# A change to a kernel

A Trainium2 kernel in Tile. Each change is traced through the code before it is run; then its result is given, and at the end why.

## The inputs

From the reference program:

~~~python
D_MODEL = 1024
BATCH = 1
SEQ = 256
DEPTH = 2
GRID_W = 64
CTX_LEN = 256
CHUNK = 64
CONV_K = 7
EPS = 1e-6
F32 = jnp.float32
M_HEADS = 16
M_HEAD_DIM = 64
M_INNER = M_HEADS * M_HEAD_DIM
M_GROUPS = 2
M_STATE = 128
M_CONV_DIM = M_INNER + 2 * M_GROUPS * M_STATE
M_IN = M_INNER + M_CONV_DIM + 2 * M_HEADS
R_HEADS = 16
R_HEAD_DIM = 64
R_W = R_HEADS * R_HEAD_DIM
R_DECAY_LORA = 64
R_AAA_LORA = 64
R_GATE_LORA = 160
R_IN = 3 * R_W + 2 * R_DECAY_LORA + 2 * R_AAA_LORA + R_GATE_LORA
R_GN_EPS = 64e-5
G_HEADS = 8
G_HEAD_DIM = 128
G_W = G_HEADS * G_HEAD_DIM
G_IN = 4 * G_W + 4 * G_HEADS
R_OFF = M_IN
G_OFF = R_OFF + R_IN
GATE_OFF = G_OFF + G_IN
N_IN = GATE_OFF + 3 * D_MODEL
D_FF = 4 * D_MODEL
kernel_name = 'hybrid_ssd_rwkv7_gdn_prefix_dit'
_first_inputs = setup_inputs
_narrow_inputs = setup_inputs
~~~

## The kernel

This version passes the check below. Parts that the changes do not touch are left out, as marked.

~~~python
import math
from contextlib import ExitStack
import concourse.bass as bass
import concourse.tile as tile
from concourse import mybir
from concourse.masks import make_identity
F32 = mybir.dt.float32
F32R = mybir.dt.float32r
AF = mybir.ActivationFunctionType
ALU = mybir.AluOpType
AX = mybir.AxisListType
D = 1024
T = 512
NL = 2
# ... lines 15 to 17 left out
GATE_OFF = 10208
# ... lines 19 to 21 left out
def weave(*parts):
    live = [[g, n, 0] for g, n in parts]
    while live:
        p = min(live, key=lambda e: (e[2] + 0.5) / e[1])
        p[2] += 1
        try:
            next(p[0])
        except StopIteration:
            live.remove(p)
            continue
        yield
def drain(g):
    for _ in g:
        pass
class Hybrid:
    def __init__(self, tc, ins, out, dbg=None):
        self.tc, self.nc, self.ins, self.out, self.dbg = tc, tc.nc, ins, out, dbg
# ... lines 39 to 41 left out
    def pool(self, name, bufs=1, space=None):
# ... lines 43 to 46 left out
    def act(self, out, in_, func, bias=0.0, scale=1.0, **kw):
        return self.nc.scalar.activation(out, in_, func, bias=bias, scale=scale, **kw)
    def tt(self, out, a, b, op=ALU.mult, eng=None):
        return (eng or self.nc.vector).tensor_tensor(out=out, in0=a, in1=b, op=op)
    def ts(self, out, a, s1, op0=ALU.mult, s2=None, op1=None, eng=None):
        e = eng or self.nc.vector
        if op1 is None:
            return e.tensor_scalar(out=out, in0=a, scalar1=s1, scalar2=None, op0=op0)
        return e.tensor_scalar(out=out, in0=a, scalar1=s1, scalar2=s2, op0=op0, op1=op1)
    def stt(self, out, a, s, b, op0=ALU.mult, op1=ALU.mult):
        return self.nc.vector.scalar_tensor_tensor(out=out, in0=a, scalar=s, in1=b, op0=op0, op1=op1)
    def mm(self, out, lhsT, rhs, start=True, stop=True, **kw):
        return self.nc.tensor.matmul(out, lhsT, rhs, start=start, stop=stop, **kw)
    def tr(self, out, in_):
        p = in_.shape[0]
        return self.nc.tensor.transpose(out, in_, self.ident[:p, :p])
    def dma(self, out, in_):
        return self.nc.sync.dma_start(out=out, in_=in_)
    def load(self, out, in_):
        return self.nc.sync.dma_start(out=out, in_=in_)
    def gen(self, shape=None, name="gen"):
        return self.ps.tile(shape or [128, 512], F32, tag="gen", name=name)
    def ggen(self, shape, name):
        return self.sp.tile(shape, F32, tag="ggen", name=name, bufs=1)
    def mmt(self, name="mm"):
        return self.mp.tile([128, T], F32, tag="mm", name=name)
# ... lines 73 to 77 left out
        self.tt(out, in_, e, ALU.pow, eng=self.nc.gpsimd)
    def consts(self, sp):
        nc, cp = self.nc, self.cp
        self.ident = cp.tile([128, 128], F32, name="ident")
# ... lines 82 to 85 left out
        gp = nc.gpsimd
# ... lines 87 to 91 left out
        self.mmask = cp.tile([128, 64], F32, name="mmask")
# ... lines 93 to 123 left out
        rows = sp.tile([128, 128], F32, name="crows")
        I = self.ins
        for li in range(NL):
# ... lines 127 to 129 left out
        ps = self.gen([128, 128], "bps")
# ... lines 131 to 136 left out
    def wblock(self, src, n=128, eng=None):
# ... lines 138 to 140 left out
            raw = self.wp.tile([128, kk, n], F32, tag="wraw", name="wraw", bufs=self.raw_bufs)
# ... lines 142 to 145 left out
    def split(self, pool, raw, shape, tag, eng=None):
# ... lines 147 to 149 left out
        self.tt(lo, raw, hi.bitcast(F32), ALU.subtract, eng=eng)
        return hi, lo
    def gemm(self, ps, w, a, t0=0, t1=T, m=128):
        ahi, alo = a
        n = 0
        for k, (whi, wlo) in enumerate(w):
# ... lines 156 to 158 left out
    def proj(self, li, col, m=128, t0=0, eng=None):
        w = self.wblock(self.ins["w_in"][li][:, col : col + m], m, eng)
        ps = self.mmt("pj")
        self.gemm(ps[0:m, t0:], w, self.h, t0, T, m)
        return ps
    def cond(self, p):
# ... lines 165 to 167 left out
        rows = p.tile([16, 128], F32, name="crw")
# ... lines 169 to 173 left out
        self.act(t, raw, AF.Tanh, scale=0.5)
# ... lines 175 to 178 left out
    def ada(self, li, blocks, pool):
# ... lines 180 to 183 left out
        for b in blocks:
# ... lines 185 to 192 left out
            S = pool.tile([128, 128], F32, tag="adaS", name="adaS", bufs=2)
# ... lines 194 to 200 left out
    def token_rms(self, x, pool, t0, n=1.0 / D):
        nc = self.nc
        acc = self.gen(name="nacc")
        for k in range(8):
            sq = pool.tile([128, T], F32, tag="nsq", name="nsq", bufs=3)
# ... lines 206 to 224 left out
    def norm_h(self, li, which, x, pool, t0=0, perm=False, rb=None):
# ... lines 226 to 229 left out
        B = mt[:, 3 * which]
        hhi = self.hp.tile([128, 8, T], F32R, tag="hhi", name="hhi")
        hlo = self.hp.tile([128, 8, T], F32R, tag="hlo", name="hlo")
        if rb is None:
            rb = self.token_rms(x, pool, t0)
        for k in range(8):
            t = pool.tile([128, T], F32, tag="nt", name="nt", bufs=3)
            for m, a in ((1, 0), (0, 256)):
# ... lines 238 to 241 left out
                src, hi, lo = t[:, sl], hhi[:, k, sl], hlo[:, k, sl]
                if perm and m == 0:
                    src = src.rearrange("p (r c) -> p c r", r=4)
# ... lines 245 to 249 left out
    def params(self, li, pp):
        nc, I = self.nc, self.ins
        pt = self.lp.tile([128, 4, 128], F32, name="ptab")
        rows = pp.tile([128, 4, 128], F32, name="prows")
        nc.gpsimd.memset(rows, 0.0)
        self.pc = {}
# ... lines 256 to 278 left out
        ps = self.gen(name="pps")
# ... lines 280 to 295 left out
    def scalars(self, li, sp):
        nc, I = self.nc, self.ins
# ... lines 298 to 301 left out
        with nc.allow_non_contiguous_dma(reason="a few columns"):
# ... lines 303 to 311 left out
        ps = self.mmt("sps")
# ... lines 313 to 328 left out
        self.act(e, e, AF.Exp, scale=-1.0)
# ... lines 330 to 365 left out
        last = sp.tile([64, 8], F32, name="slast")
# ... lines 367 to 384 left out
        for R, tk in ((R1, self.tokA), (R2, self.tokB)):
# ... lines 386 to 393 left out
        self.csM = lp.tile([128, 8, 16], F32, name="csM")
        self.dtM = lp.tile([128, 8, 16], F32, name="dtM")
        self.wM = lp.tile([128, 8, 16], F32, name="wM")
        for R, tk in ((cs[0:64], self.csM), (dt, self.dtM), (el, self.wM)):
            pt = self.gen(name="spm")
            for c in range(8):
                dup = sp.tile([64, 2, 64], F32, tag="sdup", name="sdup", bufs=2)
# ... lines 401 to 409 left out
    def shift_mix(self, ps, ti, out, m=128, t0=0):
        nc = self.nc
        s0 = t0 // 256
        u = self.rp.tile([128, 2, 258], F32, tag="smu", name="smu")
# ... lines 414 to 416 left out
        if isinstance(out, list):
            parts = [(out[s], ps[0:m, 256 * s : 256 * s + 256], u[0:m, s, 0:256]) for s in range(s0, 2)]
        else:
            o = out[0:m, t0:].rearrange("p (s t) -> p s t", s=2 - s0)
            parts = [(o, ps[0:m, t0:].rearrange("p (s t) -> p s t", s=2 - s0), u[0:m, s0:, 0:256])]
# ... lines 422 to 427 left out
    def rwkv_lora(self, li, gp):
        nc, I = self.nc, self.ins
        f = lambda ap: ap.bitcast(F32)
        a, b = slice(0, 64), slice(64, 128)
        LS = []
        gt = lambda: gp.tile([128, T], F32, tag="gt", name="gt")
        for i in range(2):
# ... lines 435 to 439 left out
            S = gp.tile([128, 2, T], F32R, tag=f"LS{i}", name="LS")
# ... lines 441 to 446 left out
        for hp in range(8):
# ... lines 448 to 463 left out
    def rwkv_gates(self, li, gp):
        nc, I = self.nc, self.ins
        t0 = 256 if li == NL - 1 else 0
# ... lines 467 to 508 left out
        Y = pool.tile([128, 8, 32], F32, tag="invY", name="invY", bufs=2 if tag == "rO" else 1)
# ... lines 510 to 522 left out
    def rwkv_proj(self, li, hp):
        nc, I, rp = self.nc, self.ins, self.rp
        last = li == NL - 1
        R = {}
        tiles = lambda tag: [rp.tile([128, 256], F32, tag=tag, name=tag, bufs=3) for _ in range(2)]
        for nm, i in (("k", 1), ("v", 2), ("r", 0)):
# ... lines 529 to 533 left out
            if nm == "k":
                R["kkn"] = kx = tiles("kkn")
                ps = self.gen([128, 4, 2], "kss")
                for q in range(2):
                    sq = rp.tile([128, 256], F32, tag="t3", name="ksq")
# ... lines 539 to 557 left out
    def rwkv_prep(self, li, hp, q):
        nc, rp = self.nc, self.rp
        skip = q == 0 and li == NL - 1
# ... lines 561 to 567 left out
        S = {}
        cs = rp.tile([128, 2, 256], F32, tag="rcs", name="rcs")
# ... lines 570 to 581 left out
        PP = rp.tile([128, 2, 8, 33], F32, tag="PP", name="PP")
# ... lines 583 to 588 left out
        self.act(PI, PP, AF.Exp, scale=HALF_W)
        self.act(PP, PP, AF.Exp, scale=-HALF_W)
# ... lines 591 to 596 left out
        S.update(W=W, PC=PC)
        for e in range(2):
            p = slice(64 * e, 64 * e + 64)
            eng = nc.gpsimd if e else None
# ... lines 601 to 641 left out
        if not skip:
# ... lines 643 to 645 left out
            pb = self.gen([128, 256], "bon")
# ... lines 647 to 666 left out
    def rwkv_inv(self, S, q, U):
# ... lines 668 to 679 left out
        XT = rp.tile([128, 8, 32], F32, tag="XT", name="XT", bufs=2)
# ... lines 681 to 685 left out
    def rwkv_scan(self, li, hp, q, S, Unext):
        nc, rp = self.nc, self.rp
        skip = q == 0 and li == NL - 1
        U, W, KT, XT, PC = S["U"], S["W"], S["KT"], S["XT"], S["PC"]
        sl = slice(256 * q, 256 * q + 256)
        A = [self.sp.tile([128, 512], F32, tag="sc", name=f"rA{d}") for d in range(2)]
        for s in range(8):
            cc = (s, 7 - s)
            for d in range(2):
# ... lines 695 to 699 left out
                Z = rp.tile([128, 64], F32, tag="Z", name="Z", bufs=2)
# ... lines 701 to 736 left out
        gT = rp.tile([128, 256], F32, tag="gT", name="gT")
# ... lines 738 to 744 left out
        self.ts(st[:, 0], st[:, 0], 1.0 / 64)
        self.tt(y, y, st[:, 0].unsqueeze(2).to_broadcast([128, 4, 64]), ALU.subtract)
        ys = rp.tile([128, 4, 64], F32, tag="ryT", name="rys")
        self.act(ys, y, AF.Square)
        nc.vector.tensor_reduce(out=st[:, 1], in_=ys, axis=AX.X, op=ALU.add)
        self.ts(st[:, 1], st[:, 1], 1.0 / 64, ALU.mult, 64e-5, ALU.add)
        self.rsqrt(st[:, 2], st[:, 1], 4)
        self.tt(y, y, st[:, 2].unsqueeze(2).to_broadcast([128, 4, 64]))
        yield
        py = self.gen([128, 256], "ryT")
        for j in range(2):
            self.tr(py[:, 128 * j : 128 * j + 128], yf[:, 128 * j : 128 * j + 128])
        yT = rp.tile([128, 256], F32, tag="ryT", name="ryT")
        self.act(yT, py, AF.Identity, bias=self.pc["r_ln_b"][:, hp : hp + 1], scale=self.pc["r_ln_g"][:, hp : hp + 1])
        self.tt(yT, yT, S["bT"], ALU.add, eng=nc.gpsimd)
        self.tt(yT, yT, gT, eng=nc.gpsimd)
        self.dma(self.yD[li][1][128 * hp : 128 * hp + 128, sl], yT)
        yield
    def rwkv_chain(self, li):
        units = [(hp, q) for hp in range(8) for q in range(2)]
        n = len(units)
# ... lines 766 to 770 left out
        yield from self.rwkv_proj(li, 0)
        for i in range(n + 2):
            parts = []
            if 1 <= i <= n:
                hp, q = units[i - 1]
                inv = self.rwkv_inv(St[i - 1], q, Us[q])
                next(inv)
            if i >= 2:
                hp, q = units[i - 2]
                parts.append((self.rwkv_scan(li, hp, q, St[i - 2], Us[1]), self.N_RS))
            if 1 <= i <= n:
                parts.append((inv, self.N_RI))
            if i < n:
                hp, q = units[i]
                parts.append((self.rwkv_prep(li, hp, q), self.N_RA))
                if q == 1 and hp < 7:
                    parts.append((self.rwkv_proj(li, hp + 1), self.N_RP))
            yield from weave(*parts)
            if i < n:
                St[i] = self.S1
    def conv(self, ps, w, b, out, pool, t0=0):
        nc, n_act = self.nc, self.n_act
        s0 = t0 // 256
        ns = 2 - s0
        x = pool.tile([128, 2, 262], F32, tag="cin", name="cin")
        nc.gpsimd.memset(x[:, s0:, 0:3], 0.0)
        nc.gpsimd.memset(x[:, s0:, 259:262], 0.0)
        nc.scalar.copy(x[:, s0:, 3:259], ps[:, t0:].rearrange("p (s t) -> p s t", s=ns))
        xs = lambda k: x[:, s0:, k : k + 256]
        pa = None
        for i in range(n_act):
            pi = pool.tile([128, 2, 256], F32, tag="cpr", name="cpr", bufs=2)
            if i or b is None:
                self.act(pi[:, s0:], xs(6 - i), AF.Copy, scale=w(6 - i))
            else:
                self.act(pi[:, s0:], xs(6 - i), AF.Identity, bias=b, scale=w(6 - i))
            if i:
                self.tt(pa, pa, pi[:, s0:], ALU.add, eng=nc.gpsimd)
            else:
                pa = pi[:, s0:]
        acc = pa
        for k in range(0, 7 - n_act):
            self.stt(acc, xs(k), w(k), acc, ALU.mult, ALU.add)
        self.act(xs(0), acc, AF.Tanh)
        self.stt(out[:, t0:].rearrange("p (s t) -> p s t", s=ns), xs(0), 1.0, acc, ALU.add, ALU.mult)
    def zsilu(self, li, col, out, t0, pool):
        ps = self.proj(li, col, 128, t0)
        t = pool.tile([128, T], F32, tag="cpr", name="zt", bufs=2)
        self.act(t[:, t0:], ps[:, t0:], AF.Tanh, scale=0.5)
        self.stt(out[:, t0:], t[:, t0:], 1.0, ps[:, t0:], ALU.add, ALU.mult)
    def gdn_conv(self, li, ti, dst, a=0):
        ps = self.proj(li, G_OFF + 128 * ti, 128, a)
        yield
        self.conv(ps, lambda k: self.gconv_col(k, ti), None, dst, self.gp, a)
        yield
    def gdn_ss(self, x, a, tag, bufs=1):
        gp = self.gp
        ps = self.ggen([128, 4], "gss")
        sq = gp.tile([128, T], F32, tag="gsq", name="gsq")
        self.act(sq[:, a:], x[:, a:], AF.Square)
        for j in range(a // 128, 4):
            self.mm(ps[:, j : j + 1], sq[:, 128 * j : 128 * j + 128], self.ones[:, 0:1])
        se = gp.tile([128, 4], F32, tag=tag, name=tag, bufs=bufs)
        self.ts(se[:, a // 128 :], ps[:, a // 128 :], EPS, ALU.add)
        return se
    N_GA = 24
    def gdn_prep(self, li, h):
        nc, gp = self.nc, self.gp
        t0 = 256 if li == NL - 1 else 0
        j0 = t0 // 128
        KQ = gp.tile([128, 2, T], F32, tag="KQ", name="KQ", bufs=2)
# ... lines 842 to 844 left out
        bb = lambda ap, n: ap.unsqueeze(2).to_broadcast([128, ap.shape[1], n])
        E = gp.tile([128, 2, 4, 64], F32, tag="gE", name="gE", bufs=2)
        E2 = gp.tile([128, 4, 64], F32, tag="gE2", name="gE2")
        for hf in range(2):
            src = self.csG[li][hf, 16 + h : 64 : 32].rearrange("d t l -> d (t l)").unsqueeze(0).to_broadcast([64, 2, 256])
            self.load(E[64 * hf : 64 * hf + 64].rearrange("p d t l -> p d (t l)"), src)
        yield from self.gdn_conv(li, 8 + h, KQ[:, 0])
        for d in range(2):
            ct = bb(self.tokA[:, :, row(d)], 64)
            if d == 1:
                self.tt(E2, E[:, d], ct, ALU.max)
                self.tt(E2, ct, E2, ALU.subtract)
            self.tt(E[:, d], E[:, d], ct, ALU.min)
            self.tt(E[:, d], E[:, d], ct, ALU.subtract)
        self.act(E, E, AF.Exp)
        self.act(E2, E2, AF.Exp)
# ... lines 861 to 869 left out
        self.ts(ncc, cc, -1.0)
        yield
        pg = self.ggen([128, 4, 64], "ggr")
        for c in range(8):
            o = slice(64 * (c % 2), 64 * (c % 2) + 64)
            kc = KQ[:, 0, 64 * c : 64 * c + 64]
            self.mm(pg[o, c // 2], kc, kc)
        Mt = gp.tile([128, 2, 4, 64], F32, tag="gMt", name="gMt")
        for d in range(2):
            self.tt(Mt[:, d], pg, E2 if d else E[:, 0])
# ... lines 880 to 889 left out
        def rest():
            yield from self.gdn_conv(li, h, KQ[:, 1], t0)
            sq = self.gdn_ss(KQ[:, 1], t0, "gsk")
            self.rsqrt(qs[:, j0:], sq[:, j0:], 4 - j0)
            self.ts(qs[:, j0:], qs[:, j0:], 128.0**-0.5)
            for d in range(2):
                ed = E[:, d, j0:]
                self.tt(ed, ed, self.gmask[:, d].unsqueeze(1).to_broadcast([128, 4 - j0, 64]), eng=nc.gpsimd)
            yield
            pg = self.ggen([128, 4, 64], "ggr")
            for c in range(t0 // 64, 8):
                o = slice(64 * (c % 2), 64 * (c % 2) + 64)
# ... lines 902 to 915 left out
        XT = self.gXT[h % 2]
# ... lines 917 to 946 left out
    N_GB = 4
    def gdn_prep2(self, li, h):
        nc, gp = self.nc, self.gp
        t0 = 256 if li == NL - 1 else 0
        KQ, V = self.G
# ... lines 952 to 959 left out
        KE = gp.tile([128, 2, 4, 128], F32, tag="gKE", name="gKE")
# ... lines 961 to 965 left out
        self.Gs.update(nv=nv, KE=KE, KQ=KQ)
        yield
    N_GS = 8
    def gdn_scan(self, li, h, S_):
        nc, gp = self.nc, self.gp
        last = li == NL - 1
        t0 = 256 if last else 0
        nv, KE, E, KQ, XT, cc, qs = (S_[n] for n in ("nv", "KE", "E", "KQ", "XT", "cc", "qs"))
        S = gp.tile([128, 2, 128], F32, tag="gS", name="gS")
        nc.gpsimd.memset(S, 0.0)
        F = [self.sp.tile([128, 4, 128], F32, tag="gsc", name=f"gF{d}") for d in range(2)]
        osb = gp.tile([128, 4, 128], F32, tag="gos", name="gos")
        for q in range(2):
            skip = q == 0 and last
            for s in range(4):
                R = gp.tile([128, 128], F32, tag="gR", name="gR")
                VP = gp.tile([128, 128], F32, tag="gVP", name="gVP", bufs=2)
                for d in range(2):
                    c = 4 * q + (s if d == 0 else 3 - s)
                    t, hf = c // 2, c % 2
                    o, cl = slice(64 * hf, 64 * hf + 64), slice(64 * c, 64 * c + 64)
# ... lines 987 to 989 left out
                    self.mm(f[o, 0], KQ[:, 0, cl], S[:, d])
                    if not skip:
                        self.mm(f[o, 1], KQ[:, 1, cl], S[:, d])
                    nec = self.necs[o, d, t, h : h + 1]
                    self.stt(R[o], f[o, 0], nec, nv[o, t], ALU.mult, ALU.add)
                    self.mm(f[o, 0], XT[o, 4 * d + t], R[o])
                    if d == 0:
                        self.act(VP[o], f[o, 0], AF.Copy, scale=cc[o, 0, t : t + 1])
                    else:
                        nc.scalar.copy(VP[o], f[o, 0])
                    if not skip:
                        self.mm(f[o, 3], E[o, d, t], VP[o])
                    if not (q == 1 and s == 3):
                        self.mm(f[:, 2], KE[o, d, t], VP[o])
                        e0 = self.ELB[:, r_, c : c + 1]
                        self.stt(S[:, d], S[:, d], e0, f[:, 2], ALU.mult, ALU.add)
                    if not skip:
                        if s < 2:
                            self.act(osb[o, t], f[o, 1], AF.Copy, scale=ec)
# ... lines 1009 to 1013 left out
    N_GF = 4
    def gdn_finish(self, li, h):
        nc, gp = self.nc, self.gp
        t0 = 256 if li == NL - 1 else 0
        osb, qs = self.Go
        zs = gp.tile([128, T], F32, tag="gzs", name="gzs")
# ... lines 1020 to 1023 left out
        sq = gp.tile([128, 4, 128], F32, tag="gsq", name="gosq")
        self.act(sq[:, j0:], ob, AF.Square)
        st = gp.tile([128, 3, 4], F32, tag="gst", name="gst")
        a, b, c = (st[:, i, j0:] for i in range(3))
        nc.vector.tensor_reduce(out=a, in_=sq[:, j0:], axis=AX.X, op=ALU.add)
# ... lines 1029 to 1031 left out
        self.ts(a, a, EPS, ALU.add)
        self.rsqrt(c, a, n)
        self.tt(c, c, qv)
        yield
        self.tt(ob, ob, c.unsqueeze(2).to_broadcast([128, n, 128]))
        yield
        py = self.ggen([128, 4, 128], "gyT")
        for t in range(j0, 4):
            self.tr(py[:, t], osb[:, t])
        yT = gp.tile([128, T], F32, tag="gsq", name="gyT")
# ... lines 1042 to 1061 stand in the diff
        for X in self.gXT:
            self.nc.gpsimd.memset(X, 0.0)
        for h in range(9):
            scan = self.gdn_scan(li, h - 1, self.Gs) if h else None
            if h == 0:
                yield from self.gdn_prep(li, 0)
            elif h < 8:
                yield from weave((scan, self.N_GS), (self.gdn_prep(li, h), self.N_GA))
# ... lines 1070 to 1152 stand in the diff
                        self.tt(v8(o), v8(P[d]), self.tokB[:, 2 * q + c // 2, r0 : r0 + 8].unsqueeze(2).to_broadcast([128, 8, 64]))
                        offs.append((c // 2, o))
                if not (q == 1 and s == 3):
                    pst = self.sp.tile([128, 512], F32, tag="sc", name="mst")
                    self.mm(pst, Bt[64 * d : 64 * d + 64, c], xw[64 * d : 64 * d + 64, c])
                    el = self.ELB[:, 32 * d + 8 * g : 32 * d + 8 * g + 8, 4 * q + c].unsqueeze(2).to_broadcast([128, 8, 64])
# ... lines 1159 to 1192 stand in the diff
            self.ts(yt, yt, ss[:, 1:2], ALU.mult, 0.5, ALU.mult)
            yield
# ... lines 1195 to 1210 stand in the diff
            nc.scalar.copy(yhi[:, k, t0:], y[:, t0:])
            self.tt(ylo[:, k, t0:], y[:, t0:], yhi[:, k, t0:].bitcast(F32), ALU.subtract)
            if k % 4 == 3:
                yield
        for n in range(8):
            tg = bp.tile([128, T], F32, tag="tg", name="tg", bufs=2)
            c = 1024 * m + 128 * n
            self.load(tg[:, t0:], self.tD[li][c : c + 128, t0:])
            w = self.wblock(I[wn][li][:, 128 * n : 128 * n + 128], 128, eng())
            ps = self.mmt("yp")
            self.gemm(ps[:, t0:], w, (yhi, ylo), t0, T)
            dst = mixed[:, n, t0:] if first else tg[:, t0:]
            self.stt(dst, tg[:, t0:], 1.0, ps[:, t0:], ALU.add, ALU.mult)
            if not first:
                self.tt(mixed[:, n, t0:], mixed[:, n, t0:], tg[:, t0:], ALU.add)
            yield
    N_G = 10
    def residual(self, li, which, x, n, ps, t0):
        for m, a in ((1, 0), (0, 256)):
            if a >= t0:
                g = self.modT[:, li, 16 + 24 * which + n, m : m + 1]
                xs = x[:, n, a : a + 256]
                self.stt(xs, ps[:, a : a + 256], g, xs, ALU.mult, ALU.add)
# ... lines 1234 to 1241 stand in the diff
                    continue
                src, hi, lo = (z[:, k, a : a + 256] for z in (mixed, mhi, mlo))
                if li % 2 == 1 and a:
                    src = src.rearrange("p (c r) -> p r c", r=4)
                    hi, lo = (z.rearrange("p (r c) -> p r c", r=4) for z in (hi, lo))
                nc.scalar.mul(hi, src, 0.5)
                self.stt(lo, src, 0.5, hi.bitcast(F32), ALU.mult, ALU.subtract)
        yield
        for n in range(8):
            w = self.wblock(I["w_out"][li][:, 128 * n : 128 * n + 128], 128, eng())
            ps = self.mmt("op")
            self.gemm(ps[:, t0:], w, (mhi, mlo), t0, T)
            self.residual(li, 0, x, n, ps, t0)
            yield
    def mlp(self, li, x, mp, eng):
        nc, I = self.nc, self.ins
        t0 = 256 if li == NL - 1 else 0
        h = self.norm_h(li, 1, x, mp, t0)
        yield
        for g in range(4):
            fhi, flo = [], []
            for n in range(8):
                w = self.wblock(I["w_ff1"][li][:, 1024 * g + 128 * n : 1024 * g + 128 * n + 128], 128, eng())
# ... lines 1265 to 1271 left out
                nc.scalar.copy(fh[:, t0:], r[:, t0:])
                self.tt(fl[:, t0:], r[:, t0:], fh[:, t0:].bitcast(F32), ALU.subtract)
                fhi.append(fh)
                flo.append(fl)
                yield
            for n in range(8):
                w = self.wblock(I["w_ff2"][li][1024 * g : 1024 * g + 1024, 128 * n : 128 * n + 128], 128, eng())
                ps = self.mmt("f2")
                i = 0
                for k, (whi, wlo) in enumerate(w):
                    for a, b in ((whi, fhi), (whi, flo), (wlo, fhi)):
                        self.mm(ps[:, t0:], a, b[k][:, t0:], start=(i == 0), stop=(i == 23))
# ... lines 1284 to 1287 left out
    def load_x(self, pool):
# ... lines 1289 to 1291 left out
        self.dma(raw[:, 0:2], self.ins["ctx"][0].rearrange("(j p) d -> p j d", p=128))
        self.dma(raw[:, 2:4], self.ins["x"][0].rearrange("(j p) d -> p j d", p=128))
        yield
        for k in range(8):
            ps = self.gen(name="xT")
            for j in range(4):
                self.tr(ps[:, 128 * j : 128 * j + 128], raw[:, j, 128 * k : 128 * k + 128])
            nc.vector.tensor_copy(x[:, k], ps)
        self.x = x
    def final(self, x, pool):
        nc = self.nc
        rows = pool.tile([8, 128], F32, name="fgr")
        self.dma(rows, self.ins["final_g"].rearrange("(r p) -> r p", p=128))
        pg = self.gen([128, 8], "fgp")
        self.tr(pg, rows)
# ... lines 1307 to 1310 left out
        for k in range(8):
# ... lines 1312 to 1314 left out
            for j in range(2):
                self.tr(ps[:, 128 * j : 128 * j + 128], xs[:, 128 * j : 128 * j + 128])
            nc.scalar.copy(out[:, :, 128 * k : 128 * k + 128], ps[:, 0:256].rearrange("p (j c) -> p j c", j=2))
        for j in range(2):
            self.dma(self.out[0, 128 * j : 128 * j + 128], out[:, j])
    def run(self):
        nc, tc = self.nc, self.tc
        dbg = self.dbg or {}
        which = dbg.get("mix", "rgm")
        stop = dbg.get("stop")
        with ExitStack() as ctx:
            self.dp = ctx.enter_context(tc.tile_pool(name="dram", bufs=4, space=bass.MemoryType.DRAM))
            dp1 = ctx.enter_context(tc.tile_pool(name="dram1", bufs=1, space=bass.MemoryType.DRAM))
            self.cp = ctx.enter_context(self.pool("consts"))
            self.hp = ctx.enter_context(self.pool("hp"))
            dt = lambda shp, nm: [dp1.tile(shp, F32, name=f"{nm}{i}") for i in range(NL)]
# ... lines 1331 to 1336 stand in the diff
            self.condD = dp1.tile([128, 8, 32], F32, name="condD")
            self.yinit = dp1.tile([128, 8, 32], F32, name="yinitD")
            self.ps = ctx.enter_context(self.psum("ps", 2))
            lay = [ExitStack() for _ in range(NL)]
            wr = [ExitStack() for _ in range(NL)]
            def open_layer(li):
                self.lp = lay[li].enter_context(self.pool(f"lp{li}"))
                wp = wr[li].enter_context(self.pool(f"wr{li}", 3))
                return wp
            wp = open_layer(0)
            with self.pool("nx") as p, self.psum("mn", 2) as self.mp:
# ... lines 1348 to 1351 left out
                drain(lx)
                x = self.x
                rb = self.token_rms(x, p, 0)
                drain(self.ada(0, range(4), p))
# ... lines 1356 to 1358 left out
                self.dma(xD, x)
            for li in range(dbg.get("layers", NL)):
                with lay[li] as s:
                    with ExitStack() as s2:
# ... lines 1363 to 1368 left out
                        self.ig = s2.enter_context(self.pool(f"ig{li}"))
                        self.rp = s2.enter_context(self.pool(f"rp{li}"))
                        rc = self.rwkv_chain(li) if "r" in which else iter(())
                        with self.pool(f"pre{li}") as pre:
                            def first():
                                yield from self.rwkv_lora(li, pre)
                                yield from weave((self.rwkv_gates(li, pre), 8), (itake(rc, 16), 16))
# ... lines 1376 to 1382 stand in the diff
                    def eng():
                        flip[0] += 1
                        return nc.vector if li == NL - 1 and flip[0] % 3 == 0 else nc.gpsimd
                    with ExitStack() as s2:
                        self.raw_bufs, self.wk, self.n_act = 2, 8, 2
                        self.wp = s2.enter_context(self.pool(f"wm{li}", 2))
                        self.sp = s2.enter_context(self.psum(f"sq{li}", 4))
                        self.mp = s2.enter_context(self.psum(f"mq{li}", 2))
                        bp = s2.enter_context(self.pool(f"bp{li}"))
                        self.jp = s2.enter_context(self.pool(f"jp{li}"))
                        mc = self.mamba_chain(li) if "m" in which else iter(())
                        if stop == f"mix{li}":
                            drain(mc)
                            for m in range(3):
                                self.dump(f"y{li}_{m}", self.yD[li][m])
                            return
                        def two():
                            yield from self.merge(li, 1, "w_br", bp, mixed, True, eng)
                            yield from self.merge(li, 2, "w_bg", bp, mixed, False, eng)
                        drain(weave((mc, 2 * self.N_M), (two(), 2 * self.N_G)))
                    with ExitStack() as s2:
# ... lines 1404 to 1408 left out
                        self.dma(x, xD)
                        bp = s2.enter_context(self.pool(f"bo{li}"))
                        ap = s2.enter_context(self.pool(f"ad{li}"))
                        ad = self.ada(0, range(4, 12), ap) if li == 0 else iter(())
                        drain(weave((self.merge(li, 0, "w_bm", bp, mixed, False, eng), self.N_G), (ad, 8)))
                        drain(self.w_out(li, x, mixed, bp, eng))
                        self.dump(f"x1_{li}", x)
                        self.dma(xD, x)
                if li < NL - 1:
                    wp = open_layer(li + 1)
                with ExitStack() as s2:
# ... lines 1420 to 1423 left out
                    self.dma(x, xD)
# ... lines 1425 to 1427 left out
                    if li < NL - 1:
                        self.params(li + 1, ap)
                    drain(weave((self.mlp(li, x, mp, eng), self.N_F), (ad, 12)))
                    self.dump(f"x2_{li}", x)
                    if li < NL - 1:
                        self.dma(xD, x)
# ... lines 1434 to 1443 left out
_INS = ["x", "c", "ctx", "c_ctx", "ada_w", "ada_b", "norm1_g", "norm2_g", "final_g", "w_in",
        "m_conv_w", "m_conv_b", "m_a_log", "m_dt_bias", "m_d", "m_norm_g",
# ... lines 1446 to 1449 left out
def kernel(**inputs):
    import numpy as _np
    import concourse.bacc as _bacc
    from concourse.bass_utils import run_bass_kernel_spmd as _run
# ... lines 1454 to 1464 left out
~~~

## The check

Each version is built for the chip and then run in the instruction-level simulator with its race detector on. The run must end, and the outputs must be finite and agree with the reference within bounds. A version can fail by a data race, a semaphore race, a deadlock, NaN or inf, wrong values, a read of memory that it has not written, or a refusal by the build. The simulator fills memory that was never written with NaN and refuses most reads of bytes that still belong to an earlier tile. Tile gives a tile its slot at its first write; tiles of one tag take their slots in the order in which the code first writes them, while other ready work may be reordered; a deadlock over slots is found when the kernel is built.

## Change 1, to the kernel above

~~~diff
--- before.py
+++ after.py
@@ -1042,20 +1042,33 @@
         self.stt(yT[:, t0:], py.rearrange("p t v -> p (t v)")[:, t0:], self.pc["g_norm_g"][:, 0:1], zs[:, t0:], ALU.mult, ALU.mult)
         self.dma(self.yD[li][2][128 * h : 128 * h + 128, t0:], yT[:, t0:])
         yield
+    N_AH = 44
     def ahead(self, li):
         nc, gp = self.nc, self.gp
         t0 = 256 if li == NL - 1 else 0
-        for i in range(32):
+        todo = []
+        for i in range(8):
+            todo += [("t", 3 * i + j) for j in range(3)] + [("z", i)] + [("c", 3 * i // 2 + j) for j in range(1 + i % 2)]
+        for kind, n in todo:
             o = gp.tile([128, T], F32, tag="gzs", name="ahead")
-            if i % 4 == 3:
-                n = i // 4
+            rows = slice(128 * n, 128 * n + 128)
+            if kind == "z":
                 self.zsilu(li, 128 * n, o, t0, gp)
-                self.dma(self.zD[li][128 * n : 128 * n + 128, t0:], o[:, t0:])
-            else:
-                n = 3 * (i // 4) + i % 4
+                self.dma(self.zD[li][rows, t0:], o[:, t0:])
+            elif kind == "t":
                 ps = self.proj(li, GATE_OFF + 128 * n, 128, t0)
                 self.act(o[:, t0:], ps[:, t0:], AF.Tanh, scale=0.5)
-                self.dma(self.tD[li][128 * n : 128 * n + 128, t0:], o[:, t0:])
+                self.dma(self.tD[li][rows, t0:], o[:, t0:])
+            else:
+                a = t0 if n >= 10 else 0
+                ps = self.proj(li, 1024 + 128 * n, 128, a)
+                yield
+                self.conv(ps, lambda k: self.pc["mconv"][:, 12 * k + n : 12 * k + n + 1], self.pc["m_conv_b"][:, n : n + 1], o, gp, a)
+                if n < 10:
+                    for d in range(2):
+                        self.dma(self.dupD[li][rows, :, d], o.rearrange("p (c l) -> p c l", l=64))
+                if n < 8 or n >= 10:
+                    self.dma(self.xcD[li][rows, t0:], o[:, t0:])
             yield
     def gdn_chain(self, li):
         self.gXT = [self.gp.tile([128, 8, 64], F32, name=f"gXT{i}") for i in range(2)]
@@ -1070,83 +1083,96 @@
             else:
                 yield from scan
             yield from weave(*([(self.gdn_prep2(li, h), self.N_GB)] if h < 8 else []), *([(self.gdn_finish(li, h - 1), self.N_GF)] if h else []))
-    N_M = 50
+    N_M = 36
     def mamba_chain(self, li):
-        for g in range(2):
-            yield from self.mamba_group(li, g)
-    def mamba_group(self, li, g):
-        nc, I, jp = self.nc, self.ins, self.jp
-        last = li == NL - 1
-        t0 = 256 if last else 0
-        X = jp.tile([128, 4, T], F32, tag="mX", name="mX")
-        B = jp.tile([128, T], F32, tag="mB", name="mB")
-        C = jp.tile([128, T], F32, tag="mC", name="mC")
-        for ti, dst, a in [(8 + g, B, 0)] + [(4 * g + i, X[:, i], 0) for i in range(4)] + [(10 + g, C, t0)]:
-            ps = self.proj(li, 1024 + 128 * ti, 128, a)
-            yield
-            self.conv(ps, lambda k, ti=ti: self.pc["mconv"][:, 12 * k + ti : 12 * k + ti + 1], self.pc["m_conv_b"][:, ti : ti + 1], dst, jp, a)
-            yield
-        Dd = jp.tile([128, 8], F32, tag="mD", name="mD")
-        self.dma(Dd, I["m_d"][li][8 * g : 8 * g + 8].unsqueeze(0).to_broadcast([128, 8]))
-        H = jp.tile([128, 2, 512], F32, tag="mH", name="mH")
-        nc.gpsimd.memset(H, 0.0)
-        self.mzs = None
-        for q in range(2):
-            yield from self.mamba_seq(li, g, q, X, B, C, Dd, H, q == 0 and last)
-    def mamba_seq(self, li, g, q, X, B, C, Dd, H, skip_out):
+        units = [(g, q) for g in range(2) for q in range(2)]
+        yield from self.mamba_prep(li, *units[0])
+        for i, (g, q) in enumerate(units):
+            S = self.mS
+            parts = [(self.mamba_seq(li, g, q, S), 8)]
+            if i + 1 < len(units):
+                parts.append((self.mamba_prep(li, *units[i + 1]), 7))
+            yield from weave(*parts)
+    def mamba_prep(self, li, g, q):
         nc, jp = self.nc, self.jp
+        skip = q == 0 and li == NL - 1
         t0 = 256 * q
         h8 = slice(8 * g, 8 * g + 8)
-        xd = None if skip_out else jp.tile([128, 4, 512], F32, tag="mxd", name="mxd")
-        xw = jp.tile([128, 4, 512], F32, tag="mxw", name="mxw")
-        Bt = jp.tile([128, 4, 128], F32, tag="mBt", name="mBt")
+        v8 = lambda ap: ap.rearrange("p (h d) -> p h d", h=8)
+        XX = jp.tile([128, 4, 4, 128], F32, tag="mXX", name="mXX")
+        BB = jp.tile([128, 4, 128], F32, tag="mBB", name="mBB")
+        tl = lambda shape, tag, b=2: jp.tile(shape, F32, tag=tag, name=tag, bufs=b)
+        S = self.mS = {}
+        dD, xD = self.dupD[li], self.xcD[li]
+        self.load(BB, dD[1024 + 128 * g : 1152 + 128 * g, 4 * q : 4 * q + 4].rearrange("p c d l -> p (c d l)"))
+        for i in range(4):
+            o = 512 * g + 128 * i
+            self.load(XX[:, i], dD[o : o + 128, 4 * q : 4 * q + 4].rearrange("p c d l -> p (c d l)"))
+        if not skip:
+            C, X, Z, E, xd = tl([128, 256], "mC"), tl([128, 4, 256], "mX"), tl([128, 4, 256], "mZ"), tl([128, 8, 4, 64], "mE"), tl([128, 4, 512], "mxd")
+            S.update(C=C, X=X, Z=Z, E=E, xd=xd)
+            for d in range(2):
+                src = self.csD[li][32 * d + 8 * g : 32 * d + 8 * g + 8, t0 : t0 + 256].unsqueeze(0).to_broadcast([64, 8, 256])
+                self.load(E[64 * d : 64 * d + 64].rearrange("p h c l -> p h (c l)"), src)
+            self.load(C, xD[1280 + 128 * g : 1408 + 128 * g, t0 : t0 + 256])
+            for D_, t in ((xD, X), (self.zD[li], Z)):
+                self.load(t, D_[512 * g : 512 * g + 512, t0 : t0 + 256].rearrange("(i p) t -> p i t", p=128))
+        yield
+        xw, Bt = tl([128, 4, 512], "mxw"), tl([128, 4, 128], "mBt")
+        S.update(xw=xw, Bt=Bt)
         pb = self.gen([128, 4, 128], "mbt")
-        v8 = lambda ap: ap.rearrange("p (h d) -> p h d", h=8)
-        dupl = lambda ap: ap.unsqueeze(1).to_broadcast([128, 2, 64])
         for c in range(4):
-            tc0 = t0 + 64 * c
-            dup = jp.tile([128, 5, 2, 64], F32, tag="mdup", name="mdup", bufs=2)
-            nc.gpsimd.tensor_copy(dup[:, 4], dupl(B[:, tc0 : tc0 + 64]))
-            nc.gpsimd.tensor_copy(dup[:, 0:4], X[:, :, tc0 : tc0 + 64].unsqueeze(2).to_broadcast([128, 4, 2, 64]))
-            self.tr(pb[:, c], dup[:, 4].rearrange("p a b -> p (a b)"))
+            self.tr(pb[:, c], BB[:, c])
+        nc.scalar.copy(Bt, pb)
+        for c in range(4):
             px = self.gen([128, 512], "mxt")
             for i in range(4):
-                self.tr(px[:, 128 * i : 128 * i + 128], dup[:, i].rearrange("p a b -> p (a b)"))
+                self.tr(px[:, 128 * i : 128 * i + 128], XX[:, i, c])
             self.tt(v8(xw[:, c]), v8(px), self.wM[:, 4 * q + c, h8].unsqueeze(2).to_broadcast([128, 8, 64]))
-            if not skip_out:
+            if not skip:
                 self.tt(v8(xd[:, c]), v8(px), self.dtM[:, 4 * q + c, h8].unsqueeze(2).to_broadcast([128, 8, 64]))
             yield
-        nc.scalar.copy(Bt, pb)
-        if not skip_out:
-            E = jp.tile([128, 8, 4, 64], F32, tag="mE", name="mE")
+        if skip:
+            return
+        cst = self.csM[:, 4 * q : 4 * q + 4, h8].rearrange("p c h -> p h c").unsqueeze(3).to_broadcast([128, 8, 4, 64])
+        self.tt(E, E, cst, ALU.min)
+        self.tt(E, E, cst, ALU.subtract)
+        self.act(E, E, AF.Exp)
+        yield
+        pc_ = self.gen([128, 4, 64], "mcb")
+        for c in range(4):
             for d in range(2):
-                src = self.csD[li][32 * d + 8 * g : 32 * d + 8 * g + 8, t0 : t0 + 256].unsqueeze(0).to_broadcast([64, 8, 256])
-                self.dma(E[64 * d : 64 * d + 64].rearrange("p h c l -> p h (c l)"), src)
-            cst = self.csM[:, 4 * q : 4 * q + 4, h8].rearrange("p c h -> p h c").unsqueeze(3).to_broadcast([128, 8, 4, 64])
-            self.tt(E, E, cst, ALU.min)
-            yield
-            self.tt(E, E, cst, ALU.subtract)
-            self.act(E, E, AF.Exp)
-            yield
-            pc_ = self.gen([128, 4, 64], "mcb")
-            for c in range(4):
-                tc0 = t0 + 64 * c
-                for d in range(2):
-                    self.mm(pc_[64 * d : 64 * d + 64, c], B[:, tc0 : tc0 + 64], C[:, tc0 : tc0 + 64])
-            cb = jp.tile([128, 4, 64], F32, tag="mcb", name="mcb")
-            self.tt(cb, pc_, self.mmask.unsqueeze(1).to_broadcast([128, 4, 64]))
-            self.tt(E.rearrange("p h c l -> p h (c l)"), E.rearrange("p h c l -> p h (c l)"), cb.rearrange("p c l -> p (c l)").unsqueeze(1).to_broadcast([128, 8, 256]))
-            yield
+                self.mm(pc_[64 * d : 64 * d + 64, c], BB[:, c, 0:64], C[:, 64 * c : 64 * c + 64])
+        cb = tl([128, 4, 64], "mcb", 1)
+        self.tt(cb, pc_, self.mmask.unsqueeze(1).to_broadcast([128, 4, 64]))
+        self.tt(E.rearrange("p h c l -> p h (c l)"), E.rearrange("p h c l -> p h (c l)"), cb.rearrange("p c l -> p (c l)").unsqueeze(1).to_broadcast([128, 8, 256]))
+        yield
+    def mamba_seq(self, li, g, q, S):
+        nc, jp = self.nc, self.jp
+        skip = q == 0 and li == NL - 1
+        t0 = 256 * q
+        v8 = lambda ap: ap.rearrange("p (h d) -> p h d", h=8)
+        if q == 0:
+            self.mH = H = jp.tile([128, 2, 512], F32, tag="mH", name="mH")
+            nc.gpsimd.memset(H, 0.0)
+            self.mDD = DD = jp.tile([128, 4, 128], F32, tag="mDD", name="mDD")
+            col = jp.tile([128, 4], F32, tag="mD", name="mD")
+            with nc.allow_non_contiguous_dma(reason="a column"):
+                for e in range(2):
+                    self.load(col[64 * e : 64 * e + 64], self.ins["m_d"][li][8 * g + e : 8 * g + 8 : 2].unsqueeze(0).to_broadcast([64, 4]))
+            for i in range(4):
+                self.ts(DD[:, i], self.ident, col[:, i : i + 1])
+        H, DD = self.mH, self.mDD
+        xw, Bt = S["xw"], S["Bt"]
         offs = []
         P = [None, None]
         for s in range(4):
             for d in range(2):
                 c = s if d == 0 else 3 - s
-                tc0 = t0 + 64 * c
-                if not skip_out:
+                if not skip:
                     if s % 2 == 0:
                         P[d] = self.sp.tile([128, 512], F32, tag="sc", name=f"mof{d}")
-                    self.mm(P[d][64 * (c % 2) : 64 * (c % 2) + 64], C[:, tc0 : tc0 + 64], H[:, d])
+                    self.mm(P[d][64 * (c % 2) : 64 * (c % 2) + 64], S["C"][:, 64 * c : 64 * c + 64], H[:, d])
                     if s % 2 == 1:
                         o = jp.tile([128, 512], F32, tag=f"mo{d}", name=f"mo{d}", bufs=2)
                         r0 = 32 * d + 8 * g
@@ -1159,34 +1185,32 @@
                     self.tt(v8(H[:, d]), v8(H[:, d]), el, eng=nc.gpsimd)
                     self.tt(H[:, d], H[:, d], pst, ALU.add)
             yield
-        if skip_out:
+        if skip:
             return
-        if self.mzs is None:
-            self.mzs = jp.tile([128, 4, T], F32, tag="mzs", name="mzs")
-            a = 256 if li == NL - 1 else 0
-            self.load(self.mzs[:, :, a:], self.zD[li][512 * g : 512 * g + 512, a:].rearrange("(i p) t -> p i t", p=128))
+        E, X, Z, xd = S["E"], S["X"], S["Z"], S["xd"]
         for t in range(2):
-            yt = jp.tile([128, 512], F32, tag="my", name="my")
-            px = self.gen([128, 512], "mxn")
-            tk = t0 + 128 * t
+            yt = jp.tile([128, 512], F32, tag="my", name="my", bufs=2)
+            tk = slice(128 * t, 128 * t + 128)
+            py = self.gen([128, 512], "myd")
             for i in range(4):
-                self.tr(px[:, 128 * i : 128 * i + 128], X[:, i, tk : tk + 128])
-            self.tt(v8(yt), v8(px), Dd.unsqueeze(2).to_broadcast([128, 8, 64]))
-            py = self.gen([128, 512], "myd")
-            for c in range(2):
-                for h in range(8):
-                    self.mm(py[64 * c : 64 * c + 64, 64 * h : 64 * h + 64], E[:, h, 2 * t + c], xd[:, 2 * t + c, 64 * h : 64 * h + 64])
-            self.tt(yt, yt, py, ALU.add)
-            yield
+                for c in range(2):
+                    o = slice(64 * c, 64 * c + 64)
+                    tc = slice(128 * t + 64 * c, 128 * t + 64 * c + 64)
+                    self.mm(py[o, 128 * i : 128 * i + 128], X[:, i, tc], DD[:, i], start=True, stop=False)
+                    for h in (2 * i, 2 * i + 1):
+                        hs = slice(64 * h, 64 * h + 64)
+                        self.mm(py[o, hs], E[:, h, 2 * t + c], xd[:, 2 * t + c, hs], start=False, stop=True)
+            first = True
             for tt_, o in offs:
                 if tt_ == t:
-                    self.tt(yt, yt, o, ALU.add, eng=nc.gpsimd)
+                    self.tt(yt, py if first else yt, o, ALU.add)
+                    first = False
             pz = self.gen([128, 512], "mzt")
             for i in range(4):
-                self.tr(pz[:, 128 * i : 128 * i + 128], self.mzs[:, i, tk : tk + 128])
+                self.tr(pz[:, 128 * i : 128 * i + 128], Z[:, i, tk])
             self.tt(yt, yt, pz)
-            sq = jp.tile([128, 512], F32, tag="mdup", name="msq", bufs=2)
-            ss = jp.tile([128, 2], F32, tag="mss", name="mss")
+            sq = jp.tile([128, 512], F32, tag="msq", name="msq", bufs=2)
+            ss = jp.tile([128, 2], F32, tag="mss", name="mss", bufs=2)
             self.act(sq, yt, AF.Square, scale=0.5, accum_out=ss[:, 0:1])
             self.ts(ss[:, 0:1], ss[:, 0:1], 1.0 / 512, ALU.mult, EPS, ALU.add)
             self.rsqrt(ss[:, 1:2], ss[:, 0:1], 1)
@@ -1195,16 +1219,16 @@
             pT = self.gen([128, 4, 128], "myT")
             for i in range(4):
                 self.tr(pT[:, i], yt[:, 128 * i : 128 * i + 128])
-            yT = jp.tile([128, 4, 128], F32, tag="myT", name="myT")
+            yT = jp.tile([128, 4, 128], F32, tag="myT", name="myT", bufs=2)
             for i in range(4):
                 self.act(yT[:, i], pT[:, i], AF.Copy, scale=self.pc["m_norm_g"][:, 4 * g + i : 4 * g + i + 1])
-            self.dma(self.yD[li][0][512 * g : 512 * g + 512, tk : tk + 128].rearrange("(i p) t -> p i t", p=128), yT)
+            self.dma(self.yD[li][0][512 * g : 512 * g + 512, t0 + 128 * t : t0 + 128 * t + 128].rearrange("(i p) t -> p i t", p=128), yT)
             yield
     def merge(self, li, m, wn, bp, mixed, first, eng):
         nc, I = self.nc, self.ins
         t0 = 256 if li == NL - 1 else 0
-        yhi = bp.tile([128, 8, T], F32R, tag="yhi", name="yhi")
-        ylo = bp.tile([128, 8, T], F32R, tag="ylo", name="ylo")
+        yhi = self.hp.tile([128, 8, T], F32R, tag="hhi", name="yhi")
+        ylo = self.hp.tile([128, 8, T], F32R, tag="hlo", name="ylo")
         for k in range(8):
             y = bp.tile([128, T], F32, tag="yk", name="yk", bufs=2)
             self.dma(y[:, t0:], self.yD[li][m][128 * k : 128 * k + 128, t0:])
@@ -1234,8 +1258,8 @@
     def w_out(self, li, x, mixed, bp, eng):
         nc, I = self.nc, self.ins
         t0 = 256 if li == NL - 1 else 0
-        mhi = bp.tile([128, 8, T], F32R, tag="yhi", name="mhi")
-        mlo = bp.tile([128, 8, T], F32R, tag="ylo", name="mlo")
+        mhi = self.hp.tile([128, 8, T], F32R, tag="hhi", name="mhi")
+        mlo = self.hp.tile([128, 8, T], F32R, tag="hlo", name="mlo")
         for k in range(8):
             for a in (0, 256):
                 if a < t0:
@@ -1331,6 +1355,7 @@
             self.csD, self.ecsD = dt([64, T], "csD"), dt([64, T], "ecsD")
             self.csG, self.elD = dt([2, 64, 4, 64], "csG"), dt([64, 8], "elD")
             self.zD, self.tD = dt([D, T], "zD"), dt([3 * D, T], "tD")
+            self.dupD, self.xcD = dt([1280, 8, 2, 64], "dupD"), dt([1536, T], "xcD")
             self.gD, self.lD = dt([D, T], "gD"), dt([D, 4, T], "lD")
             self.yD = [[dp1.tile([D, T], F32, name=f"yD{i}_{m}") for m in range(3)] for i in range(NL)]
             xD = dp1.tile([128, 8, T], F32, name="xD")
@@ -1376,7 +1401,7 @@
                             drain(weave((self.scalars(li, pre), 24), (first(), 34)))
                         self.gp = s2.enter_context(self.pool(f"gp{li}"))
                         gc = self.gdn_chain(li) if "g" in which else iter(())
-                        drain(weave((rc, 400), (self.ahead(li), 34), (gc, 8 * (self.N_GA + self.N_GS + self.N_GB + self.N_GF))))
+                        drain(weave((rc, 400), (self.ahead(li), 34 * self.N_AH // 32 + 12), (gc, 8 * (self.N_GA + self.N_GS + self.N_GB + self.N_GF))))
                     mixed_p = s.enter_context(self.pool(f"mx{li}"))
                     mixed = mixed_p.tile([128, 8, T], F32, name="mixed")
                     flip = [0]
~~~

### Trace

1. Hunks in order.
   - `ahead`: 44 items instead of 32. The conv items use tags gzs, cin, cpr and mm, and write `dupD`/`xcD`.
   - `mamba_chain`: split into `mamba_prep` and `mamba_seq`, with new jp tags (mXX, mBB, mZ, mDD, msq) and bufs=2 on several. Projections, convs, mdup and mzs are removed.
   - `mamba_seq`: D skip by matmul in the `py` bank, offsets added by VectorE.
   - `merge` and `w_out`: hi/lo tiles move to hp tags hhi/hlo.
   - `run`: two DRAM tensor lists, and a weave weight of 34*44//32+12 = 58.

2. Does `todo` name every conv once? `3 * i // 2 + j` gives i=0: 0; i=1: 1,2; i=2: 3; i=3: 4,5; i=4: 6; i=5: 7,8; i=6: 9; i=7: 10,11. That makes 12 convs, with t 0..23 and z 0..7, so 44 items. The 12 extra yields give 56 against weight 58. A weave weight only sets pacing, so the difference does not matter.

3. Is the DRAM written before it is read? For n<10, a=0, so `conv` fills all of `o`, and both d halves of `dupD` rows 0..1279 are written. `xcD` gets n 0..7 and 10,11. Rows 1024..1279 stay unwritten. Reads of `xcD` are rows 512g..512g+511 and 1280+128g onward, so the hole is not touched. In layer 1 only columns 256.. are written, and q=0 takes `skip`, so only `t0`=256 is read. `zD` is also written from column 256 and read only when not skipping. B comes from `dupD` row 1024+128g, which is n=8+g and full width. These are DRAM tiles, so Tile orders load after store.

4. The lambda in `ahead` captures `n` late, but `self.conv` is a plain function that runs before the loop moves on. `self.pc` is already in use by `gdn_finish` in that phase.

5. Can gzs deadlock? `o` is made before the yield and first written by the last `stt` of `conv`. `gdn_finish` may create and write `zs` in between. The slot goes at first write, so zs takes the single slot and `o` waits for `self.stt(yT[:, t0:], ..., zs[:, t0:], ...)`. The waiting conv holds cin and one cpr, but its mm bank is already released by `nc.scalar.copy(x...)`. The printed remainder of `gdn_finish` needs gsq, gst and ggen, not cin, cpr or mm. Its zsilu is one unbroken call before zs is live. `gdn_prep`, which does need cin, starts only after that weave ends. Later `ahead` items may fill mm while waiting, yet the finish does not ask for mm afterwards. No cycle appears in the printed lines.

6. mm pressure: a conv item keeps `ps` over a yield, as `gdn_conv` does. Its reader needs only cin, whose earlier users precede it in code order. A third projection waits and its slot is freed by a copy that does not depend on it.

7. hp reuse: does `yhi` overwrite `self.h` while it is needed? The mamba projections in the second phase were the late readers of h, and the diff removes them. `ahead` drains in the first phase. The tile framework makes the first write of `yhi` wait for h's last matmul. `merge` 1, 2, 0 and then `mhi` follow one another, with shape [128,8,T] F32R throughout. `mlp` makes its own h by `norm_h`.

8. Space for the mixing phase in bytes. New jp: XX 8192, BB 2048, C 2048, X 8192, Z 8192, E 16384, xd 16384, xw 16384, Bt 4096, cb 1024, H 4096, DD 2048, mo 8192, my 4096, msq 4096, myT 4096, in all 109568. Old jp: X 8192, B 2048, C 2048, H 4096, xd 8192, xw 8192, Bt 2048, dup 5120, E 8192, cb 1024, cin 2096, cpr 4096, mo 8192, mzs 8192, my 2048, myT 2048, in all 75824. Growth is 33744, and bp gives back 2*16384 = 32768. The net is about 1 KB plus tiny columns. The whole total rests on left-out tiles. The visible large ones (hp 32768, jp 109568, mixed 16384, yk+tg 8192) make 166912, leaving about 46000 of 208 KiB for weights, layer tables and constants. The gp pool gains no tag.

9. Double buffering: `S = self.mS` is taken before the next `mamba_prep` replaces the dict, and `mamba_seq` gets S as an argument. Unit i+2's prep begins only after unit i's sequence has been written, so two buffers suffice. XX and BB are read only inside prep, so one buffer serves. H and DD are made at q==0, even under `skip`, and are read at q==1 of the same g.

10. D matmul: `X[:, i, tc]` is K=128 channels by M=64 tokens, and `DD[:, i]` is 128x128, so the output is [64,128]. Partition p of block i is head 2i+(p>=64). `col[64 * e...]` loads 8g+e, +2, +4, +6, which matches. DD is ident times a per-partition scalar, legal on VectorE.

11. Do the start flags spoil sums? The Trainium skill's PSUM page says a first matmul clears written bits over the bank in its quadrants, not the data. For i=0,c=0 the start covers quadrants 0-1, columns 0..127, and h=0 and h=1 then add onto set bits. c=1 acts on quadrants 2-3. The i=1 start clears the bits of finished columns only, whose data stays. i=3 ends the same way. No two groups are open in one quadrant.

12. The offsets: d=0 appends t=0 at s=1 and t=1 at s=3; d=1 appends t=1, then t=0. Each t therefore meets two, and the first reads `py`, so `yt` is written before it is read. Each op has one PSUM input. GpSimd no longer takes part here, and never saw PSUM.

13. PSUM banks: gen has 2. `mbt` is copied before `mxt` starts, and `py` and `pz` are two tiles whose reads need no third. sc has 4: P[0], P[1] and two pst. Prep takes none.

14. `mm(pc_..., BB[:, c, 0:64], C...)` uses one copy of B, with the same values as before. E, cb and Bt keep their formulas, and Bt's copy only moves earlier.

15. Load shapes: `self.load(BB, ...rearrange("p c d l -> p (c d l)"))` pairs [128,4,128] with [128,512], and XX[:, i] likewise. Both sides are 512 contiguous elements per partition in the same order, so the bytes are right. Whether the builder insists on equal dims is not shown, and the Trainium skill does not say. This is the least certain operand.

16. Weighing: no printed line yields a fault. The riskiest new access is the hp reuse by `yhi`, closed by the removal of `self.proj` from the mamba path. As far as the written bits go, the accumulation is closed by the immediate `start=False` pair after each start. The residual risks are the load shapes and the unseen space total. The forecast is a pass.

Verdict before the run: it passes the check (chance of passing: 77 in 100).

### Result

The version deadlocked.

~~~text
DeadlockException: Deadlock detected!
Tile invY_9288 (needed by I-9290, InstDMACopy from kernel.py::66) is waiting for a slot of tag 'invY' (without tag= or offset=, a tile's tag is its name) of pool 'ig0' (bufs=1); all of that tag's slots are held by invY_7710.
Tile smu_8742 (needed by I-8743, InstMemset from kernel.py::414) is waiting for a slot of tag 'smu' (without tag= or offset=, a tile's tag is its name) of pool 'rp0' (bufs=1); all of that tag's slots are held by smu_8080.
Tile cin_7432 (needed by I-7433, InstMemset from kernel.py::796) is waiting for a slot of tag 'cin' (without tag= or offset=, a tile's tag is its name) of pool 'gp0' (bufs=1); all of that tag's slots are held by cin_7410.
Tile pj_7325 (needed by I-7326, InstMatmult from kernel.py::59) is waiting for a slot of tag 'mm' of pool 'mp0' (bufs=1); all of that tag's slots are held by pj_7183.
Tile whi_7632 (needed by I-7634, InstTensorCopy from kernel.py::149) is waiting for a slot of tag 'whi' (without tag= or offset=, a tile's tag is its name) of pool 'wr0' (bufs=3); all of that tag's slots are held by whi_7315, whi_7321, whi_7626.
Tile wraw_7737 (needed by I-7738, InstDMACopy from kernel.py::64) is waiting for a slot of tag 'wraw' (without tag= or offset=, a tile's tag is its name) of pool 'wr0' (bufs=2); all of that tag's slots are held by wraw_7630, wraw_7731.
Tile PP_10392 (needed by I-10393, InstMemset from kernel.py::584) is waiting for a slot of tag 'PP' (without tag= or offset=, a tile's tag is its name) of pool 'rp0' (bufs=1); all of that tag's slots are held by PP_9396.
Tile gT_9996 (needed by I-9997, InstDMACopy from kernel.py::66) is waiting for a slot of tag 'gT' (without tag= or offset=, a tile's tag is its name) of pool 'rp0' (bufs=1); all of that tag's slots are held by gT_9028.
[cut]
~~~

## Why change 1 failed

Another version passed the same check. Against the failing version:

~~~diff
--- before.py
+++ after.py
@@ -820,7 +820,6 @@
         self.stt(out[:, t0:], t[:, t0:], 1.0, ps[:, t0:], ALU.add, ALU.mult)
     def gdn_conv(self, li, ti, dst, a=0):
         ps = self.proj(li, G_OFF + 128 * ti, 128, a)
-        yield
         self.conv(ps, lambda k: self.gconv_col(k, ti), None, dst, self.gp, a)
         yield
     def gdn_ss(self, x, a, tag, bufs=1):
@@ -1050,19 +1049,21 @@
         for i in range(8):
             todo += [("t", 3 * i + j) for j in range(3)] + [("z", i)] + [("c", 3 * i // 2 + j) for j in range(1 + i % 2)]
         for kind, n in todo:
-            o = gp.tile([128, T], F32, tag="gzs", name="ahead")
+            new = lambda: gp.tile([128, T], F32, tag="gzs", name="ahead")
             rows = slice(128 * n, 128 * n + 128)
             if kind == "z":
+                o = new()
                 self.zsilu(li, 128 * n, o, t0, gp)
                 self.dma(self.zD[li][rows, t0:], o[:, t0:])
             elif kind == "t":
                 ps = self.proj(li, GATE_OFF + 128 * n, 128, t0)
+                o = new()
                 self.act(o[:, t0:], ps[:, t0:], AF.Tanh, scale=0.5)
                 self.dma(self.tD[li][rows, t0:], o[:, t0:])
             else:
                 a = t0 if n >= 10 else 0
                 ps = self.proj(li, 1024 + 128 * n, 128, a)
-                yield
+                o = new()
                 self.conv(ps, lambda k: self.pc["mconv"][:, 12 * k + n : 12 * k + n + 1], self.pc["m_conv_b"][:, n : n + 1], o, gp, a)
                 if n < 10:
                     for d in range(2):
@@ -1199,7 +1200,7 @@
                     self.mm(py[o, 128 * i : 128 * i + 128], X[:, i, tc], DD[:, i], start=True, stop=False)
                     for h in (2 * i, 2 * i + 1):
                         hs = slice(64 * h, 64 * h + 64)
-                        self.mm(py[o, hs], E[:, h, 2 * t + c], xd[:, 2 * t + c, hs], start=False, stop=True)
+                        self.mm(py[o, hs], E[:, h, 2 * t + c], xd[:, 2 * t + c, hs], start=False, stop=h % 2 == 1)
             first = True
             for tt_, o in offs:
                 if tt_ == t:
@@ -1401,7 +1402,7 @@
                             drain(weave((self.scalars(li, pre), 24), (first(), 34)))
                         self.gp = s2.enter_context(self.pool(f"gp{li}"))
                         gc = self.gdn_chain(li) if "g" in which else iter(())
-                        drain(weave((rc, 400), (self.ahead(li), 34 * self.N_AH // 32 + 12), (gc, 8 * (self.N_GA + self.N_GS + self.N_GB + self.N_GF))))
+                        drain(weave((rc, 400), (self.ahead(li), 46), (gc, 208)))
                     mixed_p = s.enter_context(self.pool(f"mx{li}"))
                     mixed = mixed_p.tile([128, 8, T], F32, name="mixed")
                     flip = [0]
~~~

The build finds a slot cycle between two tags. `gdn_conv` and the new "c" branch of `ahead` both run `ps = self.proj(...)`, `yield`, `self.conv(...)`, and the weave interleaves them. Tags `mm` and `cin` have one slot each.

The ids fit this order: pj_7183 takes `mm`. The other generator then projects (pj_7325) and also reaches its conv first, creating cin_7410. The `nc.gpsimd.memset(x[:, s0:, 0:3], 0.0)` needs no `ps`, so it takes the `cin` slot. The copy out of pj_7325 waits for `mm`. The copy that would release pj_7183 goes into cin_7432, which waits for `cin`. The message does not name the owners. With weights 320 against 58, `ahead` likely owns pj_7183. The other waits likely follow from this cycle.

The deciding rule, one tag's tiles being first written in code order, is stated with the check; the message confirms the single slots.

Removing both yields makes projection and conv one step, so `mm` and `cin` are taken in the same order. That is a cure. Keeping either yield would still let the other conv cut in. The later creation of `o` changes little, since its first write stays put. In the passing kernel `ahead` had no conv, so only the gdn chain used this `cin`.

On a chip. The build stops while the instructions are being ordered, so no program exists and nothing reaches a chip.

The trace in hindsight. Step 6 went wrong: "its reader needs only cin, whose earlier users precede it in code order." It never interleaved the two generators. The earlier `cin` user can be the conv of the later projection, which itself waits for `mm`. Its "A third projection waits" also counts two `mm` slots; there is one, so the second projection already waits. Step 5's "already released by `nc.scalar.copy(x...)`" holds for its own case, a conv that waits at its last `stt`; it does not cover a conv whose memsets have taken `cin` while that copy still waits.

The printed code showed it. `cin` has no `bufs`, and the pool default is 1. In the first phase PSUM has 8 banks: `ps` 2, live `sc` 2, live `gsc` 2, `ggen` 1, which leaves one for `mm`. The weave gives the gdn chain 320 against 58, so about five of its steps run while `ahead` holds a projection over its yield. Step 2's "only sets pacing" therefore dismissed what decides the code order. The byte sums in step 8 recount correctly.

To carry over. When a change makes a second woven generator use two single-slot tags with a yield between taking the first and the second, write out the interleaving and check that both tags are first written in the same generator order, counting a memset as the first write.
